# A change to a kernel

A Trainium2 kernel in raw Bass. Each change is traced through the code before it is run; then its result is given, and at the end why.

## The inputs

From the reference program:

~~~python
D_MODEL = 1024
BATCH = 1
SEQ = 256
DEPTH = 1
HEAD_DIM = 64
N_HEADS_FOX = 8
N_HEADS_DIL = 8
D_FOX = N_HEADS_FOX * HEAD_DIM
D_DIL = N_HEADS_DIL * HEAD_DIM
D_MIX = D_FOX + D_DIL
D_PROJ = 3 * D_FOX + 3 * D_DIL + N_HEADS_FOX
DIL_PATTERNS = ((128, 1), (512, 4), (2048, 16))
BLOCK = 128
ROPE_THETA = 10000.0
N_GROUPS = 4
EXPERTS_PER_GROUP = 8
N_EXPERTS = N_GROUPS * EXPERTS_PER_GROUP
TOP_K_INNER = 2
D_EXPERT = 512
EPS = 1e-6
NEG = -1e30
FORGET_BIAS_INIT = 3.0
CHUNK = 64
MIX_WIDTH = D_MODEL
LRU_WIDTH = MIX_WIDTH // 2
LRU_BLOCKS = 8
LRU_BLOCK = LRU_WIDTH // LRU_BLOCKS
CONV_WIDTH = 4
LRU_C = 8.0
ATT_WIDTH = MIX_WIDTH - LRU_WIDTH
ATT_HEADS = 8
ATT_HEAD_DIM = ATT_WIDTH // ATT_HEADS
LEFT_CHUNKS = 8
BAND_CHUNKS = LEFT_CHUNKS + 1
REL_CLIP = 128
MEM_LEN = 256
MEM_HEADS = 4
MEM_HEAD_DIM = D_MODEL // MEM_HEADS
PEER_HEADS = 8
N_KEYS = 128
N_EXPERTS_2 = N_KEYS * N_KEYS
PEER_TOPK = 16
PEER_KEY_DIM = 128
PEER_QUERY_DIM = 2 * PEER_KEY_DIM
PEER_BLOCK = 128
def setup_inputs(seed=0):
    out = dict(first_inputs(seed))
    for name, value in second_inputs(seed + 1).items():
        if name != "x":
            out[name + "_2"] = value
    return out
def setup_inputs(seed=0):
    import zlib
    import numpy as np
    out = dict(_drawn_inputs(seed))
    spreads = {}
    factors = {'q_norm_fox': 3.856,
     'k_norm_fox': 2.754,
     'k_norm_dil': 3.004,
     'b_router_group': 8.0,
     'b_router_expert': 4.252,
     'norm_mix_2': 2.795,
     'conv_b_2': 3.351,
     'gate_a_b_2': 8.0,
     'gate_x_b_2': 8.0,
     'norm_grp_a_2': 4.079,
     'norm_grp_b_2': 4.422,
     'norm_cross_2': 8.0,
     'norm_mem_2': 8.0,
     'norm_ffn_2': 23.165,
     'norm_final_2': 7.89}
    for name, (base, spread) in spreads.items():
        noise = np.random.default_rng([zlib.crc32(name.encode()), seed]).standard_normal(out[name].shape)
        drawn = base * np.exp(spread * noise) if base else spread * noise
        out[name] = __import__('jax').numpy.asarray(drawn.astype(out[name].dtype))
    for name, factor in factors.items():
        out[name] = (out[name] * factor).astype(out[name].dtype)
    return out
~~~

## The kernel

This version passes the check below. Parts that the changes do not touch are left out, as marked.

~~~python
import math
import numpy as np
import concourse.bass as bass
from concourse import mybir
F32 = mybir.dt.float32
FR = mybir.dt.float32r
U32 = mybir.dt.uint32
I32 = mybir.dt.int32
ALU = mybir.AluOpType
ACT = mybir.ActivationFunctionType
AX = mybir.AxisListType.X
EPS = 1e-6
NEG = -1e30
P = 128
D = 1024
CAP = 64
NPACK = 142
SHARE = 1536
SPARSE = 64
# ... lines 20 to 25 stand in the diff
CHUNKS = {name: (x, y) for name, x, y in TURNS}
BY_CHUNK = ("outf", "outd", "outa", "memo")
TURN_BANK = {"mem": (4, 5, 4, 5), "memo": (0, 2, 1, 3)}
HT_AT = {"outd": 4}
RSTDS = ["mix", "mem", "qk1", "qk0", "outd", "outf", "ffn", "mix2", "outl", "outa", "cross", "ffn2", "final"]
GROUPS = ["outd", "outf", "outa"]
AHEAD = 3
UNITS = [dict(j=j, b=b, g=g) for j in (1, 0, 2) for b in (1, 0) for g in (0, 1)]
UNITS += [dict(j=3, b=b, g=g) for g in (0, 1) for b in (0, 1)]
PLACES = [0, 1, 0, 1, 0, 1, 0, 1, 0, 1, 2, 3, 0, 1, 0, 1]
IN_ORDER = (3, 4, 5, 0, 1, 2)
BEATS1 = {
    1: [("narrow", 0)], 2: [("narrowt", 0)], 3: [("gains", 0)], 4: [("qksq", 2)], 5: [("memsum", 0), ("rope", 0)], 7: [("qksq", 3), ("memroot", 0)],
    8: [("qkroot", 1), ("rope", 1)], 9: [("qkscale", 1)], 12: [("qkturn", 1)],
    13: [("soft", 0), ("memnorm", 0), ("S", 0), ("E", 0)], 14: [("S", 1), ("E", 1)], 15: [("R", 0), ("C", 0)],
    16: [("R", 1), ("C", 1), ("P", 0), ("M", 0), ("soft", 1), ("qksq", 0)], 17: [("P", 1), ("M", 1), ("soft", 2)],
    18: [("S", 2), ("S", 3), ("E", 2), ("E", 3), ("forget", 0)], 20: [("R", 2), ("R", 3), ("C", 2), ("C", 3), ("qksq", 1), ("memturn", 0)],
    21: [("P", 2), ("P", 3), ("qkroot", 0), ("M", 2), ("M", 3), ("memturn", 4)],
    22: [("qkscale", 0), ("outdturn", 0)], 23: [("group", 0)], 24: [("qkturn", 0)], 25: [("S", 4), ("S", 5), ("E", 4), ("E", 5)], 27: [("R", 4), ("C", 4)],
    28: [("R", 5), ("C", 5), ("P", 4)], 29: [("P", 5), ("M", 4), ("M", 5)], 30: [("S", 6), ("S", 7), ("E", 6)],
    32: [("E", 7), ("R", 6), ("R", 7), ("C", 6), ("C", 7)], 33: [("P", 6), ("P", 7), ("M", 6), ("M", 7)],
    34: [("outfturn", 0), ("group", 1)],
}
BEATS2 = {
    2: [("rows", 0)], 4: [("conv", 0)], 5: [("conv", 1)], 7: [("conv", 2)], 8: [("conv", 3)], 9: [("gates", 0), ("gates", 1)],
    10: [("lru", 0)], 11: [("lru", 1)], 13: [("S", 8), ("E", 8), ("S", 9), ("E", 9)], 15: [("lru", 2)],
    16: [("R", 8), ("R", 9), ("gelu", 0), ("C", 8), ("C", 9), ("lru", 3)],
    17: [("hssq", 0), ("S", 10), ("S", 11), ("E", 10), ("E", 11), ("hssplit", 0)], 18: [("lrusum", 0)], 19: [("R", 10), ("C", 10)],
    20: [("R", 11), ("C", 11), ("P", 8), ("P", 9), ("M", 8), ("M", 9)], 21: [("P", 10), ("P", 11), ("M", 10), ("M", 11)],
    22: [("outaturn", 0)],
}
BEATSM = {0: [("MS", 12), ("MS", 13)], 1: [("ME", 12), ("ME", 13), ("MR", 12), ("MR", 13)], 2: [("MC", 12), ("MC", 13)]}
BEATS3 = {1: [("rows", 1)], 2: [("peernorm", 0)], 6: [("peerturn", 0)]}
# ... lines 59 to 84 left out
def signals(nc):
    s = Names()
    one = nc.alloc_semaphore
# ... lines 88 to 93 left out
    s.land = [one(f"tile_landed{i}") for i in range(14)]
    s.used, s.hi, s.lo_v, s.lo_g = one("tile_used"), one("tile_hi"), one("tile_lo_dve"), one("tile_lo_pool")
# ... lines 96 to 122 left out
    s.r_in, s.r_exp, s.r_share, s.r_turned, s.r_keys = (
        one("route_in"), one("route_exp"), one("route_share"), one("route_turned"), one("route_keys"))
    s.ng, s.e_a, s.e_v, s.e_g = one("neg_gates"), one("one_hots_act"), one("one_hots_dve"), one("one_hots_pool")
    s.ghot, s.weighed = one("gate_maps"), one("weighed")
    s.lists, s.moved, s.acts_kept = one("sparse_lists"), one("sparse_moved"), [one(f"acts_kept{i}") for i in range(2)]
    s.rows = [one(f"rows_landed{i}") for i in range(RING)]
    s.picked = [one(f"acts_picked{i}") for i in range(4)]
    s.summed, s.fold, s.half, s.parts, s.joint = one("row_summed"), one("fold"), one("half_out"), one("part_sums"), one("joint")
    s.w_hi, s.w_lo, s.y_sq, s.y_out = one("w_hi"), one("w_lo"), one("y_sums"), one("y_out")
    s.own_v, s.own_a = one("dve_own"), one("act_own")
    return s
def buffers(nc):
    m = Names()
    sb = lambda name, shape, dt=F32: nc.alloc_sbuf_tensor(name, shape, dt)
    twins = {}
    def twin(name, shape, piece=None):
        t = sb(name, shape)
        row = math.prod(shape[1:])
        piece = piece or row
        start = nc.sbuf_base - 4 * row
        twins[name] = piece, [nc.alloc_sbuf_tensor_at(f"{name}_parts{i}", [P, piece], FR, offset=start + 4 * piece * i)
                              for i in range(row // piece)]
        return t
    def fr(x):
        piece, names = twins[x.tensor.name]
        (_, rows), *rest = x.ap
        assert rows == P
        return bass.AP(names[x.offset // piece], x.offset % piece, [[piece, P], *rest])
    m.fr = fr
    m.BIG = BIG = twin("big", [P, 32768], 8192)
    m.FIX = FIX = twin("fix", [P, 5, 2048])
    m.ACTS, m.DS = ACTS, DS = BIG[:, 0:16384], BIG[:, 24576:32768]
    m.X = twin("x", [P, 2, D])
# ... lines 156 to 161 stand in the diff
    m.tig = sb("tig", [P, 768])
    m.tri = m.tig[:, 0:512].rearrange("p (b k) -> p b k", b=2)
    m.small = small = sb("small", [P, 952])
    m.ti = nc.alloc_sbuf_tensor("ti", [P, 16], U32)
    m.flag = nc.alloc_sbuf_tensor("flag", [1, 1], I32)
    m.PS = nc.alloc_psum_tensor("ps", [P, 8, 512], F32)
    at = [0]
    def sm(n):
        at[0] += n
        return small[:, at[0] - n:at[0]]
    m.g_mix, m.g_out, m.g_ffn, m.g_mix2, m.g_cross, m.g_mem, m.g_ffn2, m.g_grp = (sm(8) for _ in range(8))
    m.gq, m.gk, m.bf, m.br, cw, m.cb, m.gab, m.gxb, m.lam = (sm(n) for n in (1, 1, 8, 36, 16, 4, 4, 4, 4))
    m.cw = cw.rearrange("p (c w) -> p c w", c=4)
    assert at[0] == NPACK
    m.PROJ = ACTS[:, 0:6144].rearrange("p (b n) -> p b n", b=2)
    m.QK = ACTS[:, 6144:10240].rearrange("p (j c t) -> p j c t", j=4, c=4)
    m.PB = [ACTS[:, o:o + 1024] for o in (10240, 11264)]
    m.PT = [ACTS[:, o:o + 1024] for o in (12288, 13312)]
    for x in (m.HH, m.HL):
        m.PB.append(x[:, 0:4, :].rearrange("p k t -> p (k t)"))
        m.PT.append(x[:, 4:8, :].rearrange("p k t -> p (k t)"))
    m.MEM = DS[:, 6144:8192].rearrange("p (b n) -> p b n", b=2)
    m.MEMN = m.PROJ[:, :, 1536:2560]
    m.MT = [fr(DS[:, o:o + 2048]).rearrange("p (k t) -> p k t", k=8) for o in (4096, 6144)]
    m.MF = ACTS[:, 14336:14848].rearrange("p (b k) -> p b k", b=2)
    m.MD = ACTS[:, 14848:15360].rearrange("p (b k) -> p b k", b=2)
    m.ROPE = ACTS[:, 15360:15488].rearrange("p (s b f) -> p s b f", s=2, b=2)
    m.GDIL = ACTS[:, 15488:15616].rearrange("p (s d) -> p s d", s=2)
    m.WS = ACTS[:, 15616:15968]
    m.CT = ACTS[:, 15968:16224]
    m.GROWS = ACTS[:, 512:640]
    m.TAB = ACTS[:, 12288:12800].rearrange("p (w b s f) -> p w b s f", w=4, b=2, s=2)
    m.RT = [ACTS[:, 10240 + 512 * i:10752 + 512 * i].rearrange("p (b h f) -> p b h f", b=2, h=8) for i in range(4)]
# ... lines 195 to 211 left out
    m.XSH = ACTS[:, 14336:16384].rearrange("p (b n) -> p b n", b=2)
# ... lines 213 to 223 left out
    two = lambda o, n: [ACTS[:, o + n * i:o + n * i + n] for i in range(2)]
    m.XGS = [x.rearrange("p (g k s) -> p g k s", g=2, k=8) for x in two(0, 2048)]
    m.SDS = [x.rearrange("p (b e s) -> p b e s", b=2, e=8) for x in two(8192, 1024)]
    m.SCS = [x.rearrange("p (g t) -> p g t", g=4) for x in two(12288, 1024)]
# ... lines 228 to 232 left out
    R = lambda i: ACTS[:, 1024 * i:1024 * i + 1024].rearrange("p (c t) -> p c t", c=4)
    m.XR, m.XC, m.GT, m.RR, m.II, m.AA, m.BB, m.HS, m.QT, m.KT = (R(i) for i in range(10))
    m.VT = ACTS[:, 10240:11264].rearrange("p (b n) -> p b n", b=2)
    m.PB2 = [ACTS[:, o:o + 1024] for o in (11264, 12288)] + [DS[:, o:o + 512] for o in (7168, 7680)]
    m.PT2 = [ACTS[:, o:o + 1024] for o in (13312, 14336)] + [DS[:, o:o + 512] for o in (0, 512)]
    m.GW = ACTS[:, 15360:15872].rearrange("p (s c j) -> p s c j", s=2, c=4)
# ... lines 239 to 241 left out
    m.SCR = ACTS[:, 15872:16384]
    m.SQ2 = ACTS[:, 11264:13312].rearrange("p (b n) -> p b n", b=2)
# ... lines 244 to 247 left out
    m.QM = ACTS[:, 6144:8192].rearrange("p (c t) -> p c t", c=8)
    m.PM = [ACTS[:, o:o + 1024] for o in (8192, 10240)]
    m.PTM = [ACTS[:, o:o + 1024] for o in (9216, 11264)]
    m.HT2 = m.MT
    m.HTL = (fr(m.XR), fr(m.RR))
    m.DG2 = ACTS[:, 0:256].rearrange("p (b t) -> p b t", b=2)
    m.ROW2 = ACTS[:, 256:512]
    m.Y6 = m.Y[:, :, :].rearrange("p b (j h i d) -> p b j i h d", j=2, h=4, i=2)
    m.QP = DS[:, 0:4096].rearrange("p (j t) -> p j t", j=16)
    m.SC = DS[:, 4096:8192].rearrange("p (b j n) -> p b j n", b=2, j=16)
    m.W = BIG[:, 0:128 * DENSE].rearrange("p (n t) -> p n t", n=128)
    m.keys = tuple(m.tig[:, DENSE * i:DENSE * i + DENSE] for i in range(3))
    lists = m.tig[:, 3 * DENSE:768]
    m.lists = lists.rearrange("p (x k) -> p x k", x=3)
    m.vix, m.aix, m.sg = lists[:, 0:64].bitcast(U32), lists[:, 64:128].bitcast(U32), lists[:, 128:192]
    m.ROWS = [DS[:, 1024 + 1024 * i:2048 + 1024 * i] for i in range(RING)]
    yf = m.Y[:, :, :].rearrange("p b n -> p (b n)")
    part = lambda o, n: yf[:, o:o + n]
    m.r_v, m.r_ixf, m.r_tv, m.r_pa, m.r_pb = part(0, 256), part(256, 256), part(512, 128), part(640, 128), part(768, 128)
    m.r_i1, m.r_i2, m.r_gg, m.r_ix = part(896, 128), part(1024, 128), part(1152, 128), part(1280, 256).bitcast(U32)
    m.r_hs = sm(8)
    m.S2 = DS[:, 0:2048].rearrange("p (j n) -> p j n", j=16)
    m.CAND = DS[:, 0:2048].rearrange("p (h n) -> p h n", h=8)
    m.TMP = DS[:, 2048:4096]
    m.L3 = m.TMP[:, 0:384].rearrange("p (x k) -> p x k", x=3)
    m.LI = [m.TMP[:, 384 + 128 * i:512 + 128 * i] for i in range(4)]
    m.tcol = sm(1)
    EB = [x[:, :, :].rearrange("p k t -> p (k t)") for x in (m.HH, m.HL)]
    m.E1 = [EB[i // 2][:, 1024 * (i % 2):1024 * (i % 2) + 512] for i in range(4)]
    m.E2 = [EB[i // 2][:, 1024 * (i % 2) + 512:1024 * (i % 2) + 1024] for i in range(4)]
    m.NG = yf[:, 1536:1536 + DENSE]
    m.ST = [yf[:, 1792 + 128 * i:1920 + 128 * i].rearrange("p (n t) -> p n t", n=2) for i in range(2)]
    m.SQS = [[yf[:, 256 * j + 128 * i:256 * j + 128 * i + 128] for i in range(2)] for j in range(2)]
    m.XB = EB[0].rearrange("p (b n) -> p b n", b=2)
    m.gf = EB[1][:, 0:1024]
    m.WP = [DS[:, 0:768], yf[:, 0:768], yf[:, 768:1536]]
# ... lines 284 to 289 stand in the diff
    def tile_by_chunk(w, h, n0):
        return 2048, w.rearrange("(k p) n -> p k n", p=P)[:, 4 * h:4 * h + 4, n0:n0 + 512]
    def product(w, *starts):
        return [tile(w, h, n0) for n0 in starts for h in range(2)]
    def whole(src):
        return [(2048, src[:, 2048 * h:2048 * h + 2048]) for h in range(2)]
    t = Names()
    plan, split = [], []
    def add(name, tiles, halves=True):
        first[name] = len(plan)
        if halves:
# ... lines 301 to 306 stand in the diff
    add("w_outd", [tile_by_chunk(w_out, 1, n0) for n0 in (0, 512)])
    add("w_km0", product(w_kv, 0))
    add("w_vm0", product(w_kv, 1024))
    add("w_outf", [tile_by_chunk(w_out, 0, n0) for n0 in (0, 512)])
    add("w_km1", product(w_kv, 512))
    n_first = len(split)
    first["moe"] = len(plan)
# ... lines 314 to 320 stand in the diff
    add("w_k2", product(w_in2, 1536))
    add("w_gate", product(w_in2, 512))
    add("w_v2", product(w_in2, 2048))
    add("w_outl", [tile_by_chunk(w_out2, 0, n0) for n0 in (0, 512)])
    add("w_outa", [tile_by_chunk(w_out2, 1, n0) for n0 in (0, 512)])
    add("w_qm", product(a["w_q_mem_2"][0], 0, 512))
    add("w_om", [tile_by_chunk(a["w_o_mem_2"][0], h, n0) for h in range(2) for n0 in (0, 512)])
    add("w_query", product(a["w_query_2"][0], 0, 512, 1024, 1536))
    add("sub_keys", [(2048, a["sub_keys_2"])], False)
    last_tile, late = len(plan) - 1, len(split)
    four = [11, 12, 5, 6]
    of_high = lambda n: four[(n if n < n_first else n - n_first) % 4]
    ends = list(range(len(plan)))
    held = {x: [split[n] for n in range(n_first) if of_high(n) == x] for x in four}
    opens = {9: first["w_vm0"], 10: first["w_vm0"], 15: first["w_vm0"], 13: first["w_outf"] + 1, 14: first["w_outf"] + 1}
    slot = []
    for i in range(len(plan)):
        if first["moe"] <= i < first["moe"] + 3:
# ... lines 339 to 347 stand in the diff
    slot += [order[i % 3] for i in range(64)]
# ... lines 349 to 355 stand in the diff
                    default=None) for i in range(len(plan))]
    t.cut = min(i for i, k in enumerate(t.before) if k is not None and k >= first["w_lru"])
    t.place = [m.FIX[:, i, :] for i in range(3)] + [m.BIG[:, 16384 + 2048 * i:18432 + 2048 * i] for i in range(4)]
    t.place += [m.DS[:, 4096:6144], m.DS[:, 6144:8192]]
# ... lines 360 to 365 stand in the diff
    xf = m.X[:, :, :].rearrange("p b n -> p (b n)")
    t.n_first, t.late = n_first, late
    where = [of_high(n) for n in range(late)]
    t.high = [t.place[x] for x in where]
    two = four[:2]
    t.high_before = []
    for n in range(late):
        same = [k for k in range(n) if where[k] == where[n]]
        t.high_before.append(split[same[-1]] if same else None)
        if same and same[-1] < n_first <= n:
            t.high_before[n] = max(k for k in range(len(plan) - 128) if slot[k] == where[n])
    last = [max(n for n in range(late) if where[n] == x) for x in two]
    ring = sorted((0, 1), key=lambda x: last[x])
    t.high += [(xf, t.place[two[ring[0]]], t.place[two[ring[1]]])[(n - late) % 3] for n in range(late, t.n_split)]
    t.high_before += ["kept", split[last[ring[0]]], split[last[ring[1]]]] + [split[n - 3] for n in range(late + 3, t.n_split)]
    no_pe = {first["sub_keys"]}
    t.used, n = [], 0
# ... lines 383 to 388 stand in the diff
    four, all_a = ([(4 + c, e) for c in range(4)] for e in "va")
    both = lambda bank: [(bank, "a"), (bank + 1, "a")]
    every = [(f"in{x}", both(4 + 2 * (i % 2))) for i, x in enumerate(IN_ORDER)]
    every += [("outd0", add[1]), ("outd1", add[0]), ("km0", all_a), ("vm0", both(4)), ("outf0", add[0]), ("outf1", add[1]), ("km1", all_a)]
    every += [("vm1", both(4))]
    every += [("xlru", four), ("q", four), ("k", four), ("gate", four), ("v", both(4))]
    every += [(f"{x}{i}", add[i]) for x in ("outl", "outa") for i in range(2)]
    every += [("qm0", four), ("qm1", four)] + [(f"om{i}", add[i]) for i in range(2)] + [(f"qp{i}", four) for i in range(4)]
    counts, left, before, after = {"v": 0, "a": 0}, {}, {}, {}
    for name, banks in every:
        before[name] = {bank: left.get(bank) for bank, _ in banks}
        for bank, eng in banks:
            counts[eng] += 1
            left[bank] = (eng, counts[eng])
        after[name] = (counts["v"], counts["a"])
    return before, after
def w_tile(m, i):
    two = m.fr(m.WP[i % 3]).rearrange("p (c x) -> p x c", x=2)
    return m.W[:, 2 * i:2 * i + 2, :].rearrange("p n t -> p (n t)"), two[:, 0, :], two[:, 1, :]
def blocks_before(u):
    n = [x["b"] + 1 for x in UNITS[:u]]
    return sum(n), sum(k - 1 for k in n)
def pe_pass3(pe, o, l, r, first, last):
    pe.matmul(o, l[0], r[0], start=first, stop=False)
    pe.matmul(o, l[0], r[1], start=False, stop=False)
    return pe.matmul(o, l[1], r[0], start=False, stop=last)
def turned(event, k):
    return TURN0[event] + (k - CHUNKS[event][0]) // 2 + 1
def turn_bank(event, k):
    return TURN_BANK.get(event, range(4))[(k - CHUNKS[event][0]) // 2]
def chunk(event, x, k):
    return x[:, k * P:(k + 1) * P] if event in BY_CHUNK else x.rearrange("p (c k) -> p k c", k=8)[:, k, :]
def pe_turn(pe, m, s, xs, event, some=None):
# ... lines 422 to 433 left out
def pe_halves(pe, m, s, t, tile):
# ... lines 435 to 437 left out
    return m.fr(t.high[n]), m.fr(t.place[t.slot[tile]])
def pe_tokens(pe, m, s, t, tile, h, b, bank, left, ht, event, alone=False, early=False):
    n = t.split[tile]
    hi, lo = m.fr(t.high[n]), m.fr(t.place[t.slot[tile]])
    if early and b == 0:
# ... lines 443 to 454 left out
        ins.then_inc(s.used, 1)
# ... lines 456 to 466 left out
    ins.then_inc(s.used, 1)
def pe_features(pe, m, s, t, tile, h, cs, left, ht, event):
    n = t.split[tile]
    hi, lo = m.fr(t.high[n]), m.fr(t.place[t.slot[tile]])
# ... lines 471 to 481 left out
    ins.then_inc(s.used, 1)
# ... lines 483 to 488 left out
def pe_turn_narrow(pe, m, s, n, place, at, bank):
    pe.wait_ge(s.narrow_c, at + 1)
    for b in range(2):
        ins = pe.transpose(m.PS[:, bank, b * n:b * n + n], place[0:n, b * P:(b + 1) * P], m.ident[0:n, 0:n])
# ... lines 493 to 515 left out
    first = lambda i: i % 2 == 0 if u < 10 else i == 0
# ... lines 517 to 519 left out
            for g in range(2):
                o = 64 * g
                pe.matmul(S[g][:, i, 0:K], m.SEL[o:o + 8, 2 * i + g, :], m.CT[o:o + 8, 0:K], start=first(i), stop=False,
                          skip_group_check=True)
    for i in range(4):
        for g in range(2):
            o = 64 * g
            ins = pe.matmul(S[g][:, i, 0:K], qt[o:o + 64, i, b * P:(b + 1) * P], kt[o:o + 64, i, 0:K],
                            start=j != 0 and first(i), stop=True, skip_group_check=True)
            if i == 3:
                ins.then_inc(s.att_s, 1)
def pe_turn_probs(pe, m, s, u):
    b, b0 = UNITS[u]["b"], mix_bank(u)
    pb = unit_places(m, u)[0][:, 0:4 * P * (b + 1)].rearrange("p (h k) -> p h k", h=4)
    pe.wait_ge(s.att_e, u + 1)
    for kb in range(b + 1):
        for i in range(4):
            ins = pe.transpose(m.PS[:, b0 + kb, i * P:(i + 1) * P], pb[:, i, kb * P:(kb + 1) * P], m.ident)
        ins.then_inc(s.att_r, 1)
def pe_mix(pe, m, s, u):
    b, g, b0 = UNITS[u]["b"], UNITS[u]["g"], mix_bank(u)
    pt = unit_places(m, u)[1][:, 0:512 * (b + 1)].rearrange("p (b n) -> p b n", n=512)
    v = unit_inputs(m, u)[2]
    pe.wait_ge(s.att_tv, u + 1)
    if b:
        pe.wait_ge(s.att_ta, blocks_before(u + 1)[1])
    for i in range(4):
        for kb in range(b + 1):
            ins = pe.matmul(m.PS[:, b0, i * 64:(i + 1) * 64], pt[:, kb, i * P:(i + 1) * P], v(kb, 2 * i + g),
                            start=(kb == 0), stop=(kb == b))
    ins.then_inc(s.att_p, 1)
def pe_pair(pe, m, s, t, tile, lhs, banks_of, view, k_of, gathered=None):
    for h in range(2):
# ... lines 553 to 559 stand in the diff
            for bank, c0 in banks_of:
                for i, x in enumerate(two):
                    ins = pe.matmul(m.PS[64 * i:64 * i + 64, bank, :], lhs(h * k_of // 2 + k, i),
                                    view(t.place[t.slot[x]])[:, k, c0:c0 + 512],
                                    start=(h + k == 0), stop=(h == 1 and k == k_of // 2 - 1), skip_group_check=True)
        ins.then_inc(s.used, 4)
def gather_bank(n, x):
    return 6 + x % 2 if n or x < 2 else x % 2
def pe_gather(pe, m, s, n, x):
    if n == 0 and x == 0:
        pe.wait_ge(s.xs_lo, 1)
        pe.wait_ge(s.xs_lo_v, 1)
    if n % 2 == 0 and x == 0:
        pe.wait_ge(s.sd, n // 2 + 1)
    bank = gather_bank(n, x)
    for k in (2 * x, 2 * x + 1):
        for b in range(2):
            r = m.fr(m.SDS[n // 2 % 2][:, b, 4 * (n % 2):4 * (n % 2) + 4].rearrange("p e s -> p (e s)"))
            for i, y in enumerate((m.XSH, m.Y)):
                ins = pe.matmul(m.PS[:, bank, 256 * (k % 2):256 * (k % 2) + 256],
                                m.fr(m.by_row(y[:, b, :])[:, k, :]), r,
                                start=(b + i == 0), stop=(b + i == 2))
    ins.then_inc(s.g_mm, 1)
def gate_bank(q, c):
    return 5 if q else 2 + c
def pe_slot_gates(pe, m, s, q):
    pe.wait_ge(s.sd, q + 1)
    for g in range(4):
        for b in range(2):
            ins = pe.matmul(m.PS[:, 5 if q else 1, 2 * g:2 * g + 2],
                            m.fr(m.SDS[q % 2][:, b, 2 * g:2 * g + 2].rearrange("p e s -> p (e s)")).bitcast(F32),
                            m.CB[:, b, 8 * q + 2 * g:8 * q + 2 * g + 2], start=(b == 0), stop=(b == 1))
    ins.then_inc(s.gs_mm, 1)
# ... lines 593 to 608 left out
        b, half = x // 2, x % 2
# ... lines 610 to 650 left out
def pe_product(pe, m, s, t, name, tile, bank0, before, ht, event, beat, at):
    for h in range(2):
        for b in range(2):
            pe_tokens(pe, m, s, t, tile + h, h, b, bank0 + b, before[name][bank0 + b], ht, event, early=(tile + h == 0))
# ... lines 655 to 658 left out
def pe_half_out(pe, m, s, t, name, tile, half, before, event, beat, at):
    for i in range(2):
        for b in range(2):
            bank = out_banks(name)[i] + b
            pe_tokens(pe, m, s, t, tile + i, half, b, bank, before[f"{name}{i}"][bank],
# ... lines 664 to 666 left out
def tensor_first(nc, m, s, t, before, after):
# ... lines 668 to 741 left out
    for i, x in enumerate(IN_ORDER):
        if x == 2:
            pe.wait_ge(s.cum, 1)
        pe_product(pe, m, s, t, f"in{x}", f["w_in"] + 2 * i, 4 + 2 * (i % 2), before, m.HT, "mix", beat, 4 * i)
    def from_mem(name, tile, at, beat):
        for h in range(2):
            for half in range(2):
                pe_features(pe, m, s, t, tile + h, h, (2 * half, 2 * half + 1), before[name], m.MT, "mem")
                beat(at + 2 * h + half)
    pe_half_out(pe, m, s, t, "outd", f["w_outd"], 1, before, "outd", beat, 24)
    from_mem("km0", f["w_km0"], 28, beat)
    pe_product(pe, m, s, t, "vm0", f["w_vm0"], 4, before, m.MT, "mem", beat, 32)
    pe_half_out(pe, m, s, t, "outf", f["w_outf"], 0, before, "outf", beat, 36)
# ... lines 755 to 772 left out
    for g in range(16):
# ... lines 774 to 776 left out
        tile = t.first["moe"] + 12 * g
# ... lines 778 to 821 left out
def tensor_second(nc, m, s, t, before, after):
    pe = nc.tensor
    f = t.first
    for h in range(2):
# ... lines 826 to 828 left out
        for b in range(2):
            pe_tokens(pe, m, s, t, f["w_vm1"] + h, h, b, 4 + b, before["vm1"][4 + b], m.MT, "mem", early=(h == 0))
# ... lines 831 to 892 left out
    def features(name, tile, ht, event, at=None, beats=BEATS2):
        for h in range(2):
            for half in range(2):
                pe_features(pe, m, s, t, tile + h, h, (2 * half, 2 * half + 1), before[name], ht, event)
# ... lines 897 to 902 left out
    pe_product(pe, m, s, t, "v", f["w_v2"], 4, before, m.HT, "mix2", beat, 16)
    pe.wait_ge(s.hs_lo, 1)
    pe_half_out(pe, m, s, t, "outl", f["w_outl"], 0, before, None, beat, 20)
    pe_half_out(pe, m, s, t, "outa", f["w_outa"], 1, before, "outa", beat, None)
# ... lines 907 to 910 left out
    def om(h, i, b):
        pe_tokens(pe, m, s, t, f["w_om"] + 2 * h + i, h, b, (6, 4)[i] + b, before[f"om{i}"][(6, 4)[i] + b], m.HT, "memo")
# ... lines 913 to 937 left out
    SK = t.place[t.slot[tile]].rearrange("p (j n) -> p j n", j=16)
    pe.wait_ge(s.land[t.landing[tile]], 16 * t.turn[tile])
# ... lines 940 to 947 left out
    for i in range(64):
# ... lines 949 to 960 left out
        ins.then_inc(s.used, 2)
        for what, b, _ in ROUTING.get(i, ()):
            if what == "share":
# ... lines 964 to 966 left out
                for n, src in enumerate((m.r_i1, m.r_i2, m.r_gg)):
                    ins = pe.transpose(m.PS[:, 6, n * P:(n + 1) * P], src, m.ident)
# ... lines 969 to 979 left out
    def joint():
        pe.wait_ge(s.fold, 1)
        pe.wait_ge(s.parts, 2)
        for half in range(2):
# ... lines 984 to 986 left out
        ins.then_inc(s.joint, 1)
    for i in range(64):
        n = t.split[f["expert_v"] + i]
        v = [m.fr(t.high[n]), m.fr(t.place[t.slot[f["expert_v"] + i]])]
# ... lines 991 to 1012 left out
        if i == 63:
            ins.then_inc(s.half, 1)
            second_block((0,), ((0, 0), (0, 1), (1, 0))).then_inc(s.used, 1)
            joint()
            second_block((1,), ((0, 0), (0, 1), (1, 0))).then_inc(s.used, 1)
        else:
            second_block((0, 1), ((1, 0),) if i == 0 else ((0, 0), (0, 1), (1, 0))).then_inc(s.used, 2)
def share_of(t, n):
    return SHARE if n < t.split[t.first["expert_v"]] else 2048
def lo_share(m, t, n):
    tile = t.tile_of[n]
    return t.place[t.slot[tile]], t.high[n]
def dve_low(nc, m, s, t, n):
    x, hi = lo_share(m, t, n)
    end = share_of(t, n)
    nc.vector.wait_ge(s.hi, n + 1)
    nc.vector.tensor_tensor(m.fr(x[:, 0:end]), x[:, 0:end], m.fr(hi[:, 0:end]).bitcast(F32), ALU.subtract).then_inc(s.lo_v, 1)
# ... lines 1030 to 1074 left out
def dve_narrow(nc, m, s, v, n, place, at, bank, rstd, bias, dst):
    ve = nc.vector
    ve.wait_ge(s.narrow, at + 1)
    ve.tensor_copy(place[0:n, :], m.PS[0:n, bank, 0:256]).then_inc(s.narrow_c, 1)
    if rstd is not None:
        dve_narrow_add(nc, m, s, v, n, at, rstd, bias, dst)
def dve_narrow_add(nc, m, s, v, n, at, rstd, bias, dst):
    ve = nc.vector
    ve.wait_ge(s.narrow_t, at + 1)
    v.step(ve.scalar_tensor_tensor(dst(0), m.PS[:, 1, 0:n], rstd[:, 0:1], bias, ALU.mult, ALU.add))
    ve.scalar_tensor_tensor(dst(1), m.PS[:, 1, n:2 * n], rstd[:, 1:2], bias, ALU.mult, ALU.add).then_inc(s.narrow_o, 1)
# ... lines 1086 to 1142 left out
    for w, (sc, half) in enumerate(((0, 0), (1, 1), (0, 1), (1, 0))):
# ... lines 1144 to 1153 left out
    for i, (half, w) in enumerate(((x1, 0), (x2, 1), (x2, 2), (x1, 3))):
# ... lines 1155 to 1158 left out
def vector_first(nc, m, s, t, before, after, settled):
# ... lines 1160 to 1177 left out
    def beat(i):
        for what, u in BEATS1.get(i, ()):
# ... lines 1180 to 1218 left out
            elif what == "qkturn":
                o = 1 - u
                for i2 in range(2):
                    ve.wait_ge(s.qk_t, 4 * o + 2 * i2 + 1)
                    dst = m.QK[:, 2 * u + i2, 0:2, :].rearrange("p c t -> p (c t)")
                    ve.tensor_scalar(dst, m.PS[:, 2 * i2, :], 1.0 if u else (m.gq, m.gk)[i2], None, ALU.mult).then_inc(s.qk_v, 1)
# ... lines 1225 to 1259 left out
    settled.append(v.n)
# ... lines 1261 to 1264 left out
def dve_half_out(nc, m, s, t, name, tile, rstd, beat, at):
    ve = nc.vector
    dve_know(nc, s, name)
    for i in range(2):
# ... lines 1269 to 1271 left out
        wanted = (name != "outd" or i == 0) and (n < t.n_first or tile > t.first["moe"]) and n < t.late
        if wanted and (name != "outa" or i == 0):
            dve_low(nc, m, s, t, n)
        for b in range(2):
# ... lines 1276 to 1278 left out
            ve.wait_ge(s.used, t.used[tile + i] - 1 + b)
# ... lines 1280 to 1282 left out
def dve_add(nc, m, s, t, i, last):
    ve = nc.vector
    for b in range(2):
        xb = m.X[:, b, 512 * i:512 * i + 512]
        ve.wait_ge(s.used, t.used[last] - 1 + b)
# ... lines 1288 to 1381 left out
def dve_slot_gates(nc, m, s, q):
    nc.vector.wait_ge(s.gs_mm, q + 1)
    for i in range(2):
        two = m.PS[64 * i:64 * i + 64, 5 if q else 1, 0:8].rearrange("p (g e) -> p e g", e=2)
        ins = nc.vector.tensor_copy(m.GS[64 * i:64 * i + 64, 4 * q:4 * q + 4], two[:, i, :])
    ins.then_inc(s.gs, 1)
def dve_gather(nc, m, s, t, n, x):
    if n >= 2 and x == 0:
        nc.vector.wait_ge(s.used, t.used[t.first["moe"] + 12 * (2 * n - 3) + 7])
    nc.vector.wait_ge(s.g_mm, 4 * n + x + 1)
    for k in (2 * x, 2 * x + 1):
        src = m.PS[:, gather_bank(n, x), 256 * (k % 2):256 * (k % 2) + 256].rearrange("p (g s) -> p g s", g=2)
        ins = nc.vector.tensor_scalar(m.XGS[n % 2][:, :, k, :], src, m.g_ffn[:, k:k + 1], None, ALU.mult)
# ... lines 1395 to 1400 left out
def dve_experts(nc, m, s, t, v):
    ve = nc.vector
    for g in range(16):
        q, tile = g // 4, t.first["moe"] + 12 * g
# ... lines 1405 to 1422 left out
        ve.wait_ge(s.used, t.used[tile + 7])
# ... lines 1424 to 1439 left out
        ve.wait_ge(s.used, t.used[tile + 11])
        ve.wait_ge(s.gs, q + 1)
        for half in range(2):
# ... lines 1443 to 1451 left out
        for half in range(2):
# ... lines 1453 to 1455 left out
def vector_second(nc, m, s, t, before, after, own):
# ... lines 1457 to 1573 left out
    def features(name, tile, dst, scale, row=None, at=None, beats=BEATS2):
        for h in range(2):
            if at is not None:
                beat(at + 2 * h, beats)
            if h:
                if row is not None:
                    ve.wait_ge(s.row, 1 if row is m.ROW else 2)
                for c in range(4):
                    ve.wait_ge(s.used, t.used[tile + 1] - (1 if c < 2 else 0))
# ... lines 1583 to 1586 left out
                    if row is None:
                        ve.tensor_scalar(dst[:, c, :], m.PS[:, 4 + c, 0:256], scale, None, ALU.mult).then_inc(s.out_v, 1)
                    else:
                        ve.scalar_tensor_tensor(dst[:, c, :], m.PS[:, 4 + c, 0:256], scale, row, ALU.mult, ALU.mult).then_inc(s.out_v, 1)
# ... lines 1591 to 1630 left out
    first = t.split[f["expert_u"]]
# ... lines 1632 to 1645 left out
    for q in range(DENSE // 4):
        if q >= 4:
            ve.wait_ge(s.ghot, q - 3)
        else:
            ve.wait_ge(s.used, t.used[f["expert_v"] - 1])
# ... lines 1651 to 1696 left out
    ve.wait_ge(s.used, t.used[-1] - 1)
    add(1, 0)
    ve.wait_ge(s.joint, 1)
    add(0, 0)
    add(0, 1)
    ve.wait_ge(s.used, t.used[-1])
# ... lines 1703 to 1708 left out
def dve_route(nc, m, s, v, what, b, n):
# ... lines 1710 to 1780 left out
    elif what == "keys":
        ve.wait_ge(s.r_turned, b + 1)
        n, to = ((SPARSE, 0), (0, P - SPARSE))[b]
        for i, dst in enumerate(m.keys):
            ins = ve.tensor_copy(dst[:, to:to + P - n], m.PS[:, 6, i * P + n:(i + 1) * P])
        ins.then_inc(s.r_keys, 1)
    elif what == "sparse":
# ... lines 1788 to 1790 left out
        u, quad, sums, place = (h(x) for x in m.LI)
# ... lines 1792 to 1798 left out
        v.step(ve.tensor_scalar(place, i2, 64.0, m.tcol[0:SPARSE, 0:1], ALU.mult, ALU.add))
        v.settle()
        v.step(ve.scalar_tensor_tensor(sums, quad, 508.0, i2, ALU.mult, ALU.add))
        v.step(ve.scalar_tensor_tensor(place, i1, 8192.0, place, ALU.mult, ALU.add))
        v.settle()
        v.step(ve.scalar_tensor_tensor(sums, i1, 4.0, sums, ALU.mult, ALU.add))
        v.step(ve.tensor_copy(row.bitcast(U32), place))
# ... lines 1806 to 1808 left out
def act_high(nc, m, s, t, n):
    tile = t.tile_of[n]
    slot, before = t.slot[tile], t.high_before[n]
    nc.scalar.wait_ge(s.land[t.landing[tile]], 16 * t.turn[tile])
    if before == "kept":
        nc.scalar.wait_ge(s.kept, 16)
    elif before is not None:
        nc.scalar.wait_ge(s.used, t.used[before])
    nc.scalar.activation(m.fr(t.high[n]), t.place[slot], ACT.Copy).then_inc(s.hi, 1)
def act_root(nc, m, s, o, name, out, src, scale=1.0):
    assert RSTDS[o.rstd] == name
    o.rstd += 1
    nc.scalar.activation(out, src, ACT.Sqrt, scale=scale, bias=m.eps).then_inc(s.norm_root, 1)
def act_sums(nc, m, s, o, name, src, scratch, ss):
    for b in range(2):
        o.step(nc.scalar.activation(scratch[:, b, :], src[:, b, :], ACT.Square, scale=1.0 / 32, accum_out=ss[:, b:b + 1]))
# ... lines 1825 to 1860 left out
def scalar_first(nc, a, m, s, t, before, after, kvkeep, settled):
# ... lines 1862 to 1881 left out
    def beat(i):
        for what, u in BEATS1.get(i, ()):
# ... lines 1884 to 1914 left out
            elif what == "qkturn":
                n = 1 - u
                for i2 in range(2):
                    ac.wait_ge(s.qk_t, 4 * n + 2 * i2 + 2)
                    dst = m.QK[:, 2 * u + i2, 2:4, :].rearrange("p c t -> p (c t)")
                    ac.activation(dst, m.PS[:, 2 * i2 + 1, :], ACT.Copy, scale=1.0 if u else (m.gq, m.gk)[i2]).then_inc(s.qk_a, 1)
# ... lines 1921 to 1926 left out
    def leave(tile, bank, dst, b, scale=1.0):
        ac.wait_ge(s.used, t.used[tile + 1] - 1 + b)
        ac.activation(dst, m.PS[:, bank + b, :], ACT.Copy, scale=scale).then_inc(s.out_a, 1)
    def leave_features(tile, dst, cs=range(4)):
        for c in cs:
            ac.wait_ge(s.used, t.used[tile + 1] - (1 if c < 2 else 0))
            ac.activation(dst[:, c, :], m.PS[:, 4 + c, 0:256], ACT.Copy).then_inc(s.out_a, 1)
# ... lines 1934 to 1993 left out
    def gathered(n, x):
        if n >= 2 and x == 1:
            ac.wait_ge(s.used, t.used[f["moe"] + 12 * (2 * n - 3) + 7])
        ac.wait_ge(s.g_mm, 4 * n + x + 1)
        for k in (2 * x, 2 * x + 1):
            src = m.PS[:, gather_bank(n, x), 256 * (k % 2):256 * (k % 2) + 256].rearrange("p (g s) -> p g s", g=2)
            ins = ac.activation(m.XGS[n % 2][:, :, k, :], src, ACT.Copy, scale=m.g_ffn[:, k:k + 1])
# ... lines 2001 to 2008 left out
    for g in range(16):
        q, tile = g // 4, f["moe"] + 12 * g
# ... lines 2011 to 2018 left out
        ac.wait_ge(s.used, t.used[tile + 3])
# ... lines 2020 to 2028 left out
        ac.wait_ge(s.used, t.used[tile + 11])
# ... lines 2030 to 2032 left out
        for half in range(2):
# ... lines 2034 to 2037 left out
    settled.append(o.n)
def scalar_second(nc, a, m, s, t, before, after, own):
# ... lines 2040 to 2047 left out
    for b in range(2):
        ac.wait_ge(s.used, t.used[f["w_vm1"] + 1] - 1 + b)
# ... lines 2050 to 2134 left out
    for b in range(2):
        ac.wait_ge(s.used, t.used[f["w_v2"] + 1] - 1 + b)
# ... lines 2137 to 2167 left out
    first = t.split[f["expert_u"]]
    for i in range(64):
# ... lines 2170 to 2178 left out
        ac.wait_ge(s.used, t.used[f["expert_u"] + i])
        if i >= 2:
            ac.wait_ge(s.acts_kept[i % 2], 16 * (i // 2))
        src = m.PS[:, 4 + i % 2, :].rearrange("p (n t) -> p n t", n=2)
        ac.activation(m.ST[i % 2], src[:, :, 0:SPARSE], ACT.Gelu_apprx_tanh)
        ac.activation(m.W[:, 2 * i:2 * i + 2, :], src[:, :, SPARSE:256], ACT.Gelu_apprx_tanh).then_inc(s.act, 1)
# ... lines 2185 to 2203 left out
    def w_high(i):
        if i >= 3:
            ac.wait_ge(s.used, t.used[f["expert_v"] + i - 3])
# ... lines 2207 to 2241 left out
def gpsimd_second(nc, a, m, s, t, actkeep):
    po = nc.gpsimd
    first = t.split[t.first["expert_u"]]
    po.wait_ge(s.joined, 1)
    for n in range(t.n_first + 3, first + 53):
        pool_low(nc, m, s, t, n)
    table = a["expert_v_2"].rearrange("i p (j n) -> (i p j) n", j=4)
    def fetch(k):
        po.indirect_dma_start(m.ROWS[k % RING], None, table,
                              bass.IndirectOffsetOnAxis(m.vix[:, k:k + 1], 0)).then_inc(s.rows[k % RING], 16)
    po.wait_ge(s.r_keys, 2)
    po.wait_ge(s.moved, 32)
    for k in range(RING):
        fetch(k)
    for n in range(first + 53, first + 64):
        pool_low(nc, m, s, t, n)
    I2T, GTT = m.keys[1:]
    for q in range(DENSE // 4):
        if q >= 4:
            po.wait_ge(s.ghot, q - 3)
        else:
            po.wait_ge(s.used, t.used[t.first["expert_v"] - 1])
        for x in (2,) if q % 2 else (2, 3):
            tt = 4 * q + x
            ins = po.tensor_scalar(m.E2[q % 4][:, x * P:(x + 1) * P], m.iota, I2T[:, tt:tt + 1], GTT[:, tt:tt + 1],
                                   ALU.is_equal, ALU.mult)
        ins.then_inc(s.e_g, 1)
    acts = actkeep.rearrange("p (n o) -> (p n) o", o=1)
    po.wait_ge(s.acts_kept[0], 512)
    po.wait_ge(s.acts_kept[1], 512)
    def pick(k):
        po.indirect_dma_start(m.pk[:, k:k + 1], None, acts,
                              bass.IndirectOffsetOnAxis(m.aix[:, k:k + 1], 0)).then_inc(s.picked[k // 4 % 4], 16)
    for k in range(8):
        pick(k)
    for k in range(RING, SPARSE):
        po.wait_ge(s.summed, k - RING + 1)
        fetch(k)
# ... lines 2280 to 2285 stand in the diff
        dst = dst.rearrange("p (k n) -> p k n", k=4)
    if t.before[i] is not None:
        nc.sync.wait_ge(s.used, t.used[t.before[i]])
    elif t.slot[i] in (7, 8):
        nc.sync.wait_ge(s.r_keys, 2)
    elif t.slot[i] in (9, 10, 15, 16, 17):
        nc.sync.wait_ge(s.att_p, 8)
    elif t.slot[i] == 18:
        nc.sync.wait_ge(s.kv_kept, 16)
    elif t.slot[i] in (13, 14):
        nc.sync.wait_ge(s.narrow, 2)
        if t.landing[i] == 7:
            nc.sync.wait_ge(s.land[7], 48)
    nc.sync.dma_start(dst, src).then_inc(s.land[t.landing[i]], 16)
def sync_first(nc, a, m, s, t):
    sy = nc.sync
    for b in range(2):
        sy.dma_start(m.X[:, b, :], a["x"][0, b * P:(b + 1) * P, :]).then_inc(s.x_in, 16)
    for i in range(2):
        sync_tile(nc, m, s, t, i)
    sy.dma_start(m.ACTS[:, 14336:15968], a["pack_acts"]).then_inc(s.acts_in, 16)
    sy.dma_start(m.tri, a["c_tri"]).then_inc(s.acts_in, 16)
    for o in (0, 64):
        sy.dma_start(m.DS[o:o + 8, 3072:4096], a["c_sel"].rearrange("h a q -> h (a q)")).then_inc(s.acts_in, 16)
    for i in range(2, 5):
        sync_tile(nc, m, s, t, i)
    for b in range(2):
        sy.dma_start(m.MEM[:, b, :], a["mem_2"][0, b * P:(b + 1) * P, :]).then_inc(s.mem_in, 16)
    for i, c0 in enumerate((8, 56)):
        sy.dma_start(m.GROWS[8 * i:8 * i + 8, :].rearrange("k (a b) -> k a b", a=16),
                     a["pack"][:, c0:c0 + 8].rearrange("(k a) b -> k a b", a=16)).then_inc(s.gains_in, 16)
    for i in range(5, t.cut):
        sync_tile(nc, m, s, t, i)
def sync_second(nc, a, m, s, t, out, kvkeep, actkeep):
    sy = nc.sync
    sy.wait_ge(s.joined, 1)
    for i in range(t.cut, len(t.plan)):
# ... lines 2323 to 2327 left out
        if i == t.first["w_gate"]:
            sy.wait_ge(s.used, t.used[t.first["w_vm1"] + 1])
            sy.dma_start(m.BIAS[0], a["bias_2"][:, 0:1024]).then_inc(s.bias_in, 16)
            sy.dma_start(m.BIAS[1], a["bias_2"][:, 1024:3072]).then_inc(s.bias_in, 16)
        if i == t.first["w_qm"]:
            sy.wait_ge(s.att_p, 12)
            sy.wait_ge(s.kv_kept, 32)
            for dst, src in ((m.DS[:, 0:1024], kvkeep[:, 0:1024]), (m.VM[:, :, 0:512], kvkeep[:, 1024:2048].rearrange("p (b n) -> p b n", b=2)),
                             (m.DS[:, 1024:2048], kvkeep[:, 2048:3072])):
                sy.dma_start(dst, src).then_inc(s.kv_in, 16)
# ... lines 2338 to 2342 left out
def overflow(nc, a, m, s, t, value):
    ACTS = m.ACTS
    WG, WU, WD = (ACTS[:, 4096 * i:4096 * i + 4096] for i in range(3))
    wg, wu = (w.rearrange("p (k n) -> p k n", k=8) for w in (WG, WU))
    wd = WD.rearrange("p (c n) -> p c n", c=4)
    HU = ACTS[:, 12288:13312].rearrange("p (c t) -> p c t", c=4)
    XN = m.HH[:, :, :].rearrange("p k t -> p (k t)").rearrange("p (b n) -> p b n", b=2)
    HT = m.HL
    last = t.used[t.first["moe"] + 191]
# ... lines 2352 to 2380 left out
    def body_scalar():
        ac = nc.scalar
        ac.wait_ge(s.used, last)
        for e in range(32):
            if e:
                ac.wait_ge(s.ov_t, per_t * e)
            for dst, n, k in ((WG, "w_gate", 8), (WU, "w_up", 8), (WD, "w_down", 4)):
                ac.dma_start(dst, a[n][0, e].rearrange("(p k) n -> p (k n)", k=k)).then_inc(s.ov_in, 16)
# ... lines 2389 to 2391 left out
    def body_vector():
        ve = nc.vector
        ve.wait_ge(s.used, last)
# ... lines 2395 to 2423 left out
def program(nc, a, out):
    s, m = signals(nc), buffers(nc)
    t = weight_tiles(a, m)
    before, after = product_banks()
    own_a, own_v = [], []
    kvkeep = nc.dram_tensor("kvkeep", (P, 3072), F32, kind="Internal").ap()
    firsts = (tensor_first(nc, m, s, t, before, after), scalar_first(nc, a, m, s, t, before, after, kvkeep, own_a),
              vector_first(nc, m, s, t, before, after, own_v))
    sync_first(nc, a, m, s, t)
    gpsimd_first(nc, m, s, t)
    for first in firsts:
        next(first)
    surplus = nc.values_load(m.flag[0:1, 0:1], (mybir.EngineType.PE, mybir.EngineType.Activation, mybir.EngineType.DVE), min_val=0, max_val=8192)
    for first in firsts:
        next(first)
    overflow(nc, a, m, s, t, surplus)
    for first in firsts:
# ... lines 2441 to 2443 left out
    scalar_second(nc, a, m, s, t, before, after, own_a[0])
    tensor_second(nc, m, s, t, before, after)
    vector_second(nc, m, s, t, before, after, own_v[0])
# ... lines 2447 to 2507 left out
def kernel(**inputs):
# ... lines 2509 to 2511 left out
    arrays = _laid_out({k: np.asarray(v) for k, v in inputs.items()})
    aps, send = {}, {}
    for name, v in arrays.items():
        send[f"in_{name}"] = v
        aps[name] = nc.dram_tensor(f"in_{name}", v.shape, mybir.dt.from_np(v.dtype), kind="ExternalInput").ap()
# ... lines 2517 to 2520 left out
~~~

## The check

Each version is built for the chip and then run in the instruction-level simulator with its race detector on. The run must end, and the outputs must be finite and agree with the reference within bounds. A version can fail by a data race, a semaphore race, a deadlock, NaN or inf, wrong values, a read of memory that it has not written, or a refusal by the build. The simulator fills memory that was never written with NaN and refuses most reads of bytes that still belong to an earlier tile. The race detector takes semaphore waits and drains, with what follows from them, as order. Queue order serves between TensorE's matmuls and transposes, except in the row-tile case below; on another engine it does not order a compute instruction's write after an earlier compute instruction's read, whatever the distance. It also counts as data races, when nothing orders them, two engines on one PSUM bank and 32-partition quadrant, reads included; two matmuls from different row tiles of one tiling mode into one bank and quadrant; and two Pool instructions in which different Q7 cores both read or both write the same 16 partitions, the cores being counted from each operand's start partition. A wait on an engine's compute instruction covers its earlier compute instructions. Most reads of SBUF or PSUM bytes last written under another tensor's name are refused, padding included.

## Change 1, to the kernel above

~~~diff
--- before.py
+++ after.py
@@ -20,6 +20,8 @@
 DENSE = 192
 RING = 3
 MOE_PLACES = (0, 1, 2, 3, 4, 5, 6, 9, 10, 11, 12, 13, 14, 15)
+MOE_PAIRS = ((0, 1), (2, 11), (3, 4), (5, 6), (9, 10), (13, 14), (12, 15))
+WHOLE = range(6, 46)
 TURNS = [("mix", 0, 8), ("mem", 0, 8), ("outd", 4, 8), ("outf", 0, 4), ("ffn", 0, 8), ("mix2", 0, 8), ("outa", 4, 8),
          ("cross", 0, 8), ("memo", 0, 8), ("ffn2", 0, 8), ("peer", 0, 8)]
 TURN0 = {name: sum((y - x) // 2 for _, x, y in TURNS[:n]) for n, (name, _, _) in enumerate(TURNS)}
@@ -156,6 +158,7 @@
     m.HH = twin("hh", [P, 8, 256])
     m.HL = twin("hl", [P, 8, 256])
     m.HT = (fr(m.HH[:, :, :]), fr(m.HL[:, :, :]))
+    m.HX = nc.alloc_sbuf_tensor_at("hx", [P, 4096], F32, offset=nc.sbuf_base - 4 * 4096)
     m.Y = twin("y", [P, 2, D])
     ii = sb("ii", [P, 2, P])
     m.ii, m.ident, m.iota = ii, ii[:, 0, :], ii[:, 1, :]
@@ -284,6 +287,8 @@
     m.F = [EB[1][:, 1024 + 64 * i:1088 + 64 * i] for i in range(2)]
     m.PARTS = m.ROWS[0:2]
     return m
+def whole_matrices(first, i):
+    return (i - first["moe"]) // 4 in WHOLE
 def weight_tiles(a, m):
     def tile(w, h, n0):
         return 2048, w.rearrange("(p k) n -> p k n", k=8)[:, 4 * h:4 * h + 4, n0:n0 + 512]
@@ -301,6 +306,7 @@
             split.extend(range(len(plan), len(plan) + len(tiles)))
         plan.extend(tiles)
     first = t.first = {}
+    matrices = {}
     w_in, w_out, w_in2, w_out2 = a["w_in"][0], a["w_out"][0], a["w_in_2"][0], a["w_out_2"][0]
     w_kv = a["w_kv_mem_2"][0]
     add("w_in", product(w_in, *[512 * i for i in IN_ORDER]))
@@ -314,7 +320,8 @@
     for e in range(0, 32, 2):
         for w, k in (("w_gate", 8), ("w_up", 8), ("w_down", 4)):
             one, two = (whole(a[w][0, i].rearrange("(p k) n -> p (k n)", k=k)) for i in (e, e + 1))
-            plan += [one[0], two[0], one[1], two[1]]
+            matrices.update({len(plan): (w, e), len(plan) + 2: (w, e + 1)})
+            plan += one + two if whole_matrices(first, len(plan)) else [one[0], two[0], one[1], two[1]]
     add("w_vm1", product(w_kv, 1536))
     add("w_lru", product(w_in2, 0))
     add("w_q2", product(w_in2, 1024))
@@ -339,9 +346,14 @@
             slot.append(16 + i - first["moe"])
             continue
         moe = first["moe"] <= i < first["w_vm1"]
+        if len(slot) > i:
+            continue
         free = (3, 4) if i == last_tile else MOE_PLACES if moe else range(5)
         end = lambda x: max([ends[k] for k in range(i) if slot[k] == x] + held.get(x, [])[-1:], default=opens.get(x, -1))
-        slot.append(min(free, key=end))
+        if moe and whole_matrices(first, i):
+            slot += min(MOE_PAIRS, key=lambda two: max(end(x) for x in two))
+        else:
+            slot.append(min(free, key=end))
     add("expert_u", [x for i in range(32) for x in whole(a["expert_u_2"][i])])
     add("expert_v", [x for i in range(32) for x in whole(a["expert_v_2"][i])])
     order = sorted(range(3), key=lambda x: max(k for k in range(last_tile) if slot[k] == x))
@@ -349,7 +361,12 @@
     slot += [(7, 8, order[1], order[2], order[0])[i % 5] for i in range(64)]
     t.plan, t.slot = plan, slot
     t.landing = [{13: 7, 14: 8, 15: 13, 16: 7, 17: 7, 18: 7}.get(x, x) for x in slot]
+    t.joint = [i for i in range(first["moe"], first["w_vm1"], 2) if whole_matrices(first, i) and (slot[i], slot[i + 1]) != (12, 15)]
+    for i in t.joint:
+        t.landing[i + 1] = None
     t.turn = [t.landing[:i + 1].count(t.landing[i]) for i in range(len(plan))]
+    for i in t.joint:
+        t.landing[i + 1], t.turn[i + 1] = t.landing[i], t.turn[i]
     for i in range(3):
         t.turn[first["moe"] + i] = 3
     t.before = [max([k for k in range(i) if slot[k] == slot[i]] + (held.get(slot[i], [])[-1:] if i < len(plan) - 128 else []),
@@ -360,6 +377,9 @@
     t.place += [m.ACTS[:, 4096:6144], m.ACTS[:, 6144:8192], m.FIX[:, 3, :], m.FIX[:, 4, :]]
     t.place += [x[:, :, :].rearrange("p k t -> p (k t)") for x in (m.HH, m.HL)] + [m.ACTS[:, 10240:12288]]
     t.place += [m.ACTS[:, 2048:4096], m.ACTS[:, 12288:14336], m.DS[:, 0:2048]]
+    t.two_places = {0: m.FIX[:, 0:2, :], 2: m.FIX[:, 2:4, :], 3: m.BIG[:, 16384:20480], 5: m.BIG[:, 20480:24576],
+                    9: m.ACTS[:, 4096:8192], 13: m.HX[:, :]}
+    t.matrix = {i: a[w][0, e].rearrange("(p k) n -> p (k n)", p=P) for i, (w, e) in matrices.items()}
     t.split = {tile: n for n, tile in enumerate(split)}
     t.n_split = len(split)
     t.tile_of = split
@@ -383,6 +403,10 @@
     for i in range(len(plan)):
         n += 0 if i in no_pe else 2
         t.used.append(n)
+    for i in range(first["moe"], first["w_vm1"], 4):
+        if whole_matrices(first, i):
+            half, end = t.used[i + 1], t.used[i + 3]
+            t.used[i:i + 4] = [half, end, half, end]
     return t
 def product_banks():
     add = [[(6, "v"), (7, "v")], [(4, "v"), (5, "v")]]
@@ -553,7 +577,7 @@
         if gathered is not None:
             pe.wait_ge(s.g_v, 2 * gathered + h + 1)
             pe.wait_ge(s.g_a, 2 * gathered + h + 1)
-        two = (tile + 2 * h, tile + 2 * h + 1)
+        two = (tile + h, tile + 2 + h) if whole_matrices(t.first, tile) else (tile + 2 * h, tile + 2 * h + 1)
         for x in two:
             pe.wait_ge(s.land[t.landing[x]], 16 * t.turn[x])
         for k in range(k_of // 2):
@@ -2280,6 +2304,17 @@
         if k - RING + 8 < SPARSE:
             pick(k - RING + 8)
 def sync_tile(nc, m, s, t, i):
+    if i - 1 in t.joint:
+        return
+    if i in t.joint:
+        for k in t.before[i:i + 2]:
+            nc.sync.wait_ge(s.used, t.used[k])
+        dst = t.two_places[t.slot[i]]
+        src = t.matrix[i]
+        if len(dst.shape) == 3:
+            src = src.rearrange("p (h n) -> p h n", h=2)
+        nc.sync.dma_start(dst, src).then_inc(s.land[t.landing[i]], 16)
+        return
     n, src = t.plan[i]
     dst = t.place[t.slot[i]][:, 0:n]
     if len(src.shape) == 3:
~~~

### Trace

1. The hunks, in order.
- Constants: `MOE_PAIRS` (seven pairs of places) and `WHOLE = range(6, 46)`.
- `m.HX`: a new F32 tensor of 4096 columns laid over `hh` and `hl`.
- `whole_matrices(first, i)`: true when quad `(i - first["moe"]) // 4` is 6 to 45.
- `matrices = {}`: tile index to (weight, expert).
- Plan order in whole quads becomes `one0, one1, two0, two1`.
- Slot choice: whole quads take a pair of places at once.
- `t.joint`, `t.landing`, `t.turn`: a joint pair shares one `land` semaphore and turn.
- `t.two_places`, `t.matrix`: destination and source of the single DMA.
- `t.used` in whole quads becomes `[half, end, half, end]`.
- `pe_pair`: `two` picks `tile + h, tile + 2 + h`.
- `sync_tile`: one DMA of 4096 columns per joint pair, none for its second tile.

2. Indices. Write f for `first["moe"]`. There are 16 × 3 = 48 quads; whole ones cover f+24 to f+183. `range(first["moe"], first["w_vm1"], 2)` yields the even offsets, in whole quads the first tile of each matrix. In the slot loop `slot += min(MOE_PAIRS, ...)` adds two entries, and the odd trip leaves by `if len(slot) > i: continue`. For tiles before f the quad number is negative, and `moe and` guards the call as well. After f+183 the loop appends singly again, so the lengths stay aligned.

3. Source layout. `whole` cut `"(p k) n -> p (k n)"` with k=8 (gate, up: 1024 rows) or k=4 (down: 512 rows) into columns 0:2048 and 2048:4096. `t.matrix` uses the same pattern with `p=P`, giving the same k and a [128, 4096] view. `matrices` keys `len(plan)` to expert e and `len(plan) + 2` to e+1, matching `one + two`. The entries for quads that are not whole are never read, since only `t.joint` indexes them.

4. Destinations against `t.place`. Places 0–2 are FIX rows 0–2, 3–6 are BIG 16384 to 24576 in steps of 2048, 9 and 10 are ACTS 4096:6144 and 6144:8192, 11 and 12 are FIX rows 3 and 4, 13 and 14 are HH and HL.
- (0,1): `FIX[:, 0:2, :]`. (2,11): `FIX[:, 2:4, :]`, rows 2 and 3.
- (3,4): `BIG[:, 16384:20480]`. (5,6): `BIG[:, 20480:24576]`. (9,10): `ACTS[:, 4096:8192]`.
- (12,15) is not contiguous, is excluded from `t.joint`, and keeps two DMAs, on `land[12]` and `land[13]`.
The 3-D destinations get `"p (h n) -> p h n", h=2`. Shapes agree, F32 to F32, with contiguous rows on the SP queue.

5. `pe_pair` by hand, tile T. h=0: `two = (T, T+2)` = one0, two0. h=1: `(T+1, T+3)` = one1, two1. Index i=0 is expert e and i=1 is e+1, as in the old order, where h=0 gave `(T, T+1)` = one0, two0. The products are unchanged.

6. Landing counts. For a joint pair `landing[i+1]` is None while turns are counted, so `land[landing[i]]` counts one per DMA; the second tile then copies landing and turn. Does `land[7]`, shared by places 13, 16, 17, 18 and 7, stay consistent? Tiles f..f+2 count 1, 2, 3 and are overwritten to 3; the first single tile on place 13 gets turn 4; later joint DMAs on (13,14) add one each. `land[8]` gets nothing from joint pairs and its count skips the None entries, so later tiles in place 8 wait for the right multiple of 16. A new DMA on one semaphore is issued only after the `used` wait for the earlier tile in the same place, which the PE consumed after waiting for that earlier landing. Two increments are therefore never in flight on it.

7. `t.used`. With base n a quad had n+2, n+4, n+6, n+8, while `ins.then_inc(s.used, 4)` yields n+4 after h=0 and n+8 after h=1. Now T and T+2 are free at n+4, T+1 and T+3 at n+8, which is when step 5 reads them. The waits written in the expert loops and in `overflow` use `tile + 3`, `+ 7`, `+ 11` and `f + 191`, all last entries, still `end`. The joint waits cover `t.before[i]` and `t.before[i+1]`; the second is an `end` value, so both halves of the earlier matrix are read.

8. Can `t.before` be None in a joint pair, so that `t.used[k]` fails? Tiles f+3..f+23 are 21 single picks by smallest `end` over 14 places. The first 14 take every place once, because a picked place has an end above all untouched ones. Every place has a predecessor by f+24, and the special opening waits stay in the single path. Deadlock: the predecessor is picked by oldest end among seven pairs, and a quad needs two, so it lies in an earlier quad whose matmuls need only earlier DMAs.

9. The new name. `sbuf_base - 4 * 4096` after the two twins of 8192 bytes each starts at `hh` and ends with `hl`, and no space is added. The address is right. The question is under which name those bytes are written and read. Before the change tiles in places 13 and 14 were written through `t.place[...]`, views of `hh` and `hl`. Now a joint pair writes `dst = t.two_places[13]` = `m.HX[:, :]`, a tensor named `"hx"`. The reader is unchanged: `view(t.place[t.slot[x]])[:, k, c0:c0 + 512]` in `pe_pair`, built from `m.HH` and `m.HL`.

10. Could `view` lead to `hx`? Its definition is among the left-out lines. The diff leaves it unchanged, so it cannot name `hx`, which did not exist, and `hx` is not entered in `twins`. It yields `hh`/`hl` or, through `fr`, `hh_parts0`/`hl_parts0`. The wait `pe.wait_ge(s.land[7], 16 * turn)` gives order but does not change the name of the last writer. The check states that most reads of bytes last written under another tensor's name are refused. The other five destinations are views of `fix` and `big`, the names the single DMAs already wrote under, so only (13,14) changes its writing name.

11. Is (13,14) picked? There are 80 pair picks over 7 pairs, least recently used first. Once a pair is picked its end is the newest, so the first seven picks, f+24 to f+37, cover all seven pairs, and (13,14) returns every seventh pick. It is in `t.joint`, since only (12,15) is excluded. The first matmul on that matrix, within quads 6 to 9, reads bytes last written as `hx`, on every schedule.

12. Ordering of the `hx` write itself. It follows the `used` waits for both places, which cover the PE's reads of the earlier tiles there, so no race comes ahead of the refused read. The build has legal shapes and an in-range offset.

13. Weighing. Indices, layouts, semaphore counts and waits close in steps 2 to 8 and 12. The one fault is certain once the expert phase starts: `pe_pair` reads `hh`/`hl` bytes that the joint DMA last wrote under `hx`. The remaining doubt is that the kernel's own twins alias names, and lines that handle this are not all printed. The forecast is a refused read of data belonging to another tensor.

Verdict before the run: it reads memory that it has not written, or goes out of bounds (chance of passing: 17 in 100).

### Result

The version read memory that it had not written, or went out of bounds.

~~~text
RuntimeError: Attempt to read data for sbuf tensor hh (id: 15) accessed memory that's potentially conflicting with
  - hx_57 (line 161, 
~~~

## Trying a fix

Steps 9 to 11 found this fault: the refused read is of `hh`, and `hx_57`, allocated at line 161, is the overlay `m.HX` that the joint DMA on places 13 and 14 writes. The message is cut after that line number. One shared name for both halves keeps the joint DMA.

~~~diff
--- before.py
+++ after.py
@@ -156,8 +156,7 @@
     m.ACTS, m.DS = ACTS, DS = BIG[:, 0:16384], BIG[:, 24576:32768]
     m.X = twin("x", [P, 2, D])
-    m.HH = twin("hh", [P, 8, 256])
-    m.HL = twin("hl", [P, 8, 256])
+    m.HX = twin("hx", [P, 4096], 2048)
+    m.HH, m.HL = (m.HX[:, 2048 * i:2048 * i + 2048].rearrange("p (k t) -> p k t", k=8) for i in range(2))
     m.HT = (fr(m.HH[:, :, :]), fr(m.HL[:, :, :]))
-    m.HX = nc.alloc_sbuf_tensor_at("hx", [P, 4096], F32, offset=nc.sbuf_base - 4 * 4096)
     m.Y = twin("y", [P, 2, D])
     ii = sb("ii", [P, 2, P])
~~~

`HH` and `HL` become views of the one tensor `hx`, so the joint DMA writes under the name that places 13 and 14 are read by. `fr` still finds one 2048-column piece for each half, and the space stays 16384 bytes per partition. Counts and waits are unchanged. The risks are a left-out line that needs `m.HH` as a tensor handle rather than a view, and a second fault that the refused read hid. Both look small beside the direct cure. Chance of passing: 84 in 100.

The patched version passed the check.

The run confirms that with `HH` and `HL` as views of `hx` the check passes; the patched version was not run on a chip. The patch only quiets the check: every address, DMA and wait is as before, so the forecast's "direct cure" is a cure of names alone. No order is added, the joint DMA stays, and nothing is given up. The printed code shows no other destination to mend.

## Why change 1 failed

The rule comes from the check's description: most reads of bytes last written under another tensor's name are refused. Before the change the single DMAs wrote through `t.place`, the same name the matmul read. By the code, only the checker objects: the bytes are the same, and `pe.wait_ge(s.land[t.landing[x]], 16 * t.turn[x])` waits for a full 16 from each DMA counted up to that one; the Trainium skill (DMA: Bandwidth & Descriptors) says that only the full 16 means all data has landed. A chip run: not run.

The trace in hindsight. The forecast was right. Step 9 decided it, and step 11 showed that the pair is reached within f+24 to f+37. Two claims are false, without effect on the result. Step 7 says that the wait for the second place is on an `end` value. That holds where its predecessor lies in a whole quad; at the first pick of each joint pair the predecessors are single tiles from before f+24, which need not be two halves of one matrix or carry an `end` value. Each place is still safe, since the loop waits for the tile last held in each of the two places. Step 6 says that two increments are never in flight on one semaphore, but tiles f to f+2 (places 16 to 18) share `land[7]` with no `used` wait between them. All three have turn 3, so the matmuls wait for 48, which covers all three. Step 10 rested on the left-out definition of `view` and left open `hh` or `hh_parts0`; the message names `hh`. Step 13's doubt, that unprinted lines might handle the alias, is settled: they do not. The patched version keeps the change's plan order, landings, turns and `t.used`, which agrees with the results of steps 2 to 5, 7, 8 and 12 in the simulator. No second fault showed.

To carry over. When a change lays a new tensor over existing ones with `alloc_sbuf_tensor_at` so that one DMA can fill both, check that every read of what that DMA wrote takes its view from the tensor the DMA writes; a semaphore wait gives order but leaves the last writer's name as it is.
